# A change to a kernel

A Trainium2 kernel in raw Bass. Each change is traced through the code before it is run; then its result is given, and at the end why.

## The inputs

From the reference program:

~~~python
D_MODEL = 1024
BATCH = 1
SEQ = 512
DEPTH = 2
DEC_BATCH = 1
DEC_SEQ = 64
PAST_LEN = 256
CHUNK = 64
N_A = DEPTH // 2
N_B = DEPTH - N_A
A_HEADS = 16
Q_LORA = 384
KV_LORA = 256
NOPE_DIM = 64
ROPE_DIM = 32
V_DIM = 64
QK_DIM = NOPE_DIM + ROPE_DIM
ROPE_THETA = 10000.0
Q_BLOCK = 128
B_HEADS = 16
B_HEAD_DIM = D_MODEL // B_HEADS
LEFT_CHUNKS = 8
B_WINDOW = LEFT_CHUNKS * CHUNK
REL_CLIP = 128
P_HEADS = 8
N_KEYS = 128
N_EXPERTS = N_KEYS * N_KEYS
P_DKEY = 128
P_HALF = P_DKEY // 2
P_TOPK = 16
PEER_BLOCK = 128
NEG = -1e30
kernel_name = "yoco_mla_band_peer_stream_step"
_drawn_inputs = setup_inputs
def setup_inputs(seed: int = 0) -> dict:
    key = jax.random.key(seed)
    ks = iter(jax.random.split(key, 48))
    def nrm(shape, scale):
        return jax.random.normal(next(ks), shape, jnp.float32) * scale
    def gain(shape):
        return 1.0 + nrm(shape, 0.05)
    D = D_MODEL
    b_cache = min(B_WINDOW, PAST_LEN)
    return {
        "x_prompt": nrm((BATCH, SEQ, D), 1.0),
        "x_sample": nrm((DEC_BATCH, DEC_SEQ, D), 1.0),
        "c_prompt": nrm((BATCH, D), 1.0),
        "c_sample": nrm((DEC_BATCH, D), 1.0),
        "cache_a_ckv": nrm((N_A, DEC_BATCH, PAST_LEN, KV_LORA), 1.0),
        "cache_a_krope": nrm((N_A, DEC_BATCH, PAST_LEN, ROPE_DIM), 1.0),
        "cache_b_k": nrm((DEC_BATCH, b_cache, B_HEADS, B_HEAD_DIM), 1.0),
        "cache_b_v": nrm((DEC_BATCH, b_cache, B_HEADS, B_HEAD_DIM), 1.0),
        "ada_w": nrm((DEPTH, D, 6 * D), 0.5 * D ** -0.5),
        "ada_b": nrm((DEPTH, 6 * D), 0.02),
        "norm_mix_w": gain((DEPTH, D)),
        "norm_ffn_w": gain((DEPTH, D)),
        "a_w_in": nrm((N_A, D, Q_LORA + KV_LORA + ROPE_DIM), D ** -0.5),
        "a_q_lora_norm": gain((N_A, Q_LORA)),
        "a_kv_lora_norm": gain((N_A, KV_LORA)),
        "a_w_uq": nrm((N_A, Q_LORA, A_HEADS * QK_DIM), Q_LORA ** -0.5),
        "a_w_ukv": nrm((N_A, KV_LORA, A_HEADS * (NOPE_DIM + V_DIM)), KV_LORA ** -0.5),
        "a_q_norm": gain((N_A, QK_DIM)),
        "a_k_norm": gain((N_A, QK_DIM)),
        "a_w_o": nrm((N_A, A_HEADS * V_DIM, D), (A_HEADS * V_DIM) ** -0.5),
        "kv_ada_w": nrm((D, 2 * D), 0.5 * D ** -0.5),
        "kv_ada_b": nrm((2 * D,), 0.02),
        "kv_norm_w": gain((D,)),
        "b_w_kv": nrm((D, 2 * B_HEADS * B_HEAD_DIM), D ** -0.5),
        "b_k_norm": gain((B_HEAD_DIM,)),
        "b_w_q": nrm((N_B, D, B_HEADS * B_HEAD_DIM), D ** -0.5),
        "b_q_norm": gain((N_B, B_HEAD_DIM)),
        "b_rel_bias": nrm((N_B, B_HEADS, 2 * REL_CLIP + 1), 0.5),
        "b_w_o": nrm((N_B, B_HEADS * B_HEAD_DIM, D), (B_HEADS * B_HEAD_DIM) ** -0.5),
        "p_w_q": nrm((DEPTH, D, P_HEADS * P_DKEY), D ** -0.5),
        "p_subkeys": nrm((DEPTH, P_HEADS, 2, N_KEYS, P_HALF), P_HALF ** -0.5),
        "p_u": nrm((DEPTH, N_EXPERTS, D), D ** -0.5),
        "p_v": nrm((DEPTH, N_EXPERTS, D), P_HEADS ** -0.5),
    }
def setup_inputs(seed=0):
    import zlib
    import numpy as np
    out = dict(_drawn_inputs(seed))
    spreads = {}
    factors = {'cache_a_krope': 3.75,
     'norm_ffn_w': 2.802,
     'a_q_lora_norm': 8.0,
     'a_q_norm': 8.0,
     'a_k_norm': 8.0,
     'b_q_norm': 8.0,
     'b_rel_bias': 2.943}
    for name, (base, spread) in spreads.items():
        noise = np.random.default_rng([zlib.crc32(name.encode()), seed]).standard_normal(out[name].shape)
        drawn = base * np.exp(spread * noise) if base else spread * noise
        out[name] = __import__('jax').numpy.asarray(drawn.astype(out[name].dtype))
    for name, factor in factors.items():
        out[name] = (out[name] * factor).astype(out[name].dtype)
    return out
~~~

## The kernel

This version passes the check below. Parts that the changes do not touch are left out, as marked.

~~~python
from contextlib import ExitStack
import numpy as np
import concourse.bass as bass
from concourse import mybir
F32 = mybir.dt.float32
U32 = mybir.dt.uint32
ALU = mybir.AluOpType
ACT = mybir.ActivationFunctionType
AX = mybir.AxisListType
D = 1024
C = D // 128
SEQ = 512
DEC = 64
PAST = 256
CHUNK = 64
HEADS = 16
Q_LORA = 384
KV_LORA = 256
# ... lines 19 to 21 left out
QK = NOPE + ROPE
# ... lines 23 to 26 left out
PH = 8
NKEYS = 128
TOPK = 16
# ... lines 30 to 33 left out
TILES = 5
PT = SEQ // 128
ROWS = [128] * PT + [DEC]
# ... lines 37 to 51 stand in the diff
def build(nc, a, o):
    ctx = ExitStack()
    with ctx:
        def sb(name, n, parts=128, dt=F32):
            return ctx.enter_context(nc.sbuf_tensor(name, [parts, n], dt))
        sem_names = {}
        def sem(name):
            if name not in sem_names:
                sem_names[name] = ctx.enter_context(nc.semaphore(name))
# ... lines 61 to 67 stand in the diff
        kn_r = sb("kn_r", HEADS * QK)
        qT_r = sb("qT_r", HEADS * 128)
        hT_r = sb("hT_r", D)
        lat_r = sb("lat_r", LAT)
        latT_r = sb("latT_r", 5 * 128)
        ident = sb("ident", 128)
        zero = sb("zero", 1)
        eps = sb("eps", 1)
        rope = sb("rope", PT * ROPE)
        rows_r = sb("rows_r", Q_LORA + KV_LORA)
        qkw = sb("qkw", 2 * QK)
        modT = sb("modT", 2 * MODS * C)
        normw = sb("normw", 5 * C)
        gain = sb("gain", 2 * 5 * C)
        iota = sb("iota", TOPK)
# ... lines 83 to 90 stand in the diff
        xn = T1[:, 0:D]
        ada_bias = S[0:2, 0:MODS * D]
        ada_w = [W[:, b * 4096:(b + 1) * 4096].rearrange("p (c n) -> p c n", c=C) for b in range(4)]
        csT = cT[:, 2 * 2 * C:3 * 2 * C].rearrange("p (c s) -> p c s", s=2)
        w_in = W[:, 0:C * LAT].rearrange("p (c n) -> p c n", c=C)
        w_uq = W[:, C * LAT:C * LAT + 3 * HEADS * QK].rearrange("p (c n) -> p c n", c=3)
        w_oA = W[:, 9984:9984 + C * D].rearrange("p (c n) -> p c n", c=C)
        KTa = S[:, 0:HEADS * SEQ].rearrange("p (h s) -> p h s", h=HEADS)
        Va = S[:, 8192:8192 + 4 * D].rearrange("p (t n) -> p t n", t=4)
        w_ukv = S[:, 12288:16384].rearrange("p (c n) -> p c n", c=2)
# ... lines 101 to 116 left out
        strips = [S[:, 13824 + STRIP * b:13824 + STRIP * (b + 1)] for b in range(2)]
        biased = [S[:, 14848 + 512 * b:15360 + 512 * b] for b in range(2)]
        qTb = qT_r[:, 0:D].rearrange("p (c n) -> p c n", c=C)
        w_pq = w_q
        FT = 8192
        cand = W[:, FT:FT + 2048]
        hot = W[:, FT + 2048:FT + 4096]
        hrow = [W[:, FT + 4096 + D * b:FT + 4096 + D * (b + 1)] for b in range(2)]
        qsb = W[:, FT + 6144:FT + 7168]
        val = W[:, FT + 7168:FT + 7424].rearrange("p (g k) -> p g k", k=TOPK)
        ind = W[:, FT + 7424:FT + 7680].bitcast(U32).rearrange("p (g k) -> p g k", k=TOPK)
        indf = W[:, FT + 7680:FT + 7936].rearrange("p (g k) -> p g k", k=TOPK)
        best = W[:, FT + 7936:FT + 8064].rearrange("p (h k) -> p h k", k=TOPK)
# ... lines 130 to 142 stand in the diff
        gainv = gain[:, :].rearrange("p (s n c) -> p s n c", s=2, n=5)
        normv = normw[:, :].rearrange("p (n c) -> p n c", n=5)
        Gv = G[:, :].rearrange("p (s n) -> p s n", s=2)
# ... lines 146 to 152 left out
        norm_at = {x: i for i, x in enumerate(order)}
        KEYS_A = [("new", t) for t in range(PT)] + [("past", 0), ("past", 1), ("new", PT)]
        key_at = {x: i for i, x in enumerate(KEYS_A)}
# ... lines 156 to 175 stand in the diff
            def __call__(self, ins):
                self.n += 1
                ins.then_inc(self.sem, 1)
                self.eng.wait_ge(self.sem, self.n)
        block = ctx.enter_context(nc.Block())
        @block.sync
        def _(sp):
# ... lines 183 to 186 left out
            with sp.Fori(0, ADA_BLOCKS // 4) as r:
                for b in range(4):
                    sp.wait_ge(sem("ada_freed"), r * 4 + b + 1)
                    sp.dma_start(ada_w[b], a["ada_w"][bass.ds(r * 4 + b, 1), :, :].rearrange("a p (c n) -> (a p) c n", c=C)).then_inc(sem(f"ada_w{b}_loaded"), 16)
# ... lines 191 to 228 left out
            for layer in range(2):
                sp.wait_ge(sem("q_multiplied"), unit(layer, TILES - 1) + 1)
                load(w_pq, a["p_w_q"][layer].rearrange("(p c) n -> p c n", c=C), "w_pq_loaded")
                sp.wait_ge(sem("mixed"), unit(layer, TILES - 1) + 1)
# ... lines 233 to 240 left out
                sp.wait_ge(sem("experts_added"), unit(0, TILES - 1) + 1)
# ... lines 242 to 263 left out
            for t in range(TILES):
                sp.wait_ge(sem("experts_added"), unit(1, t) + 1)
# ... lines 266 to 272 left out
        def _(pe):
            nc_t = pe
# ... lines 275 to 288 left out
            def attention(layer, t):
# ... lines 290 to 326 left out
                for h in range(HEADS + 2):
                    if layer == 1 and t + 1 < TILES and h == AT_TURN:
                        if t:
                            pe.wait_ge(sem("mixed"), unit(1, t))
# ... lines 331 to 348 left out
            pe.sem_inc(sem("ada_freed"), 4)
# ... lines 350 to 357 left out
            def keys_A(kind, k):
                n = key_at[kind, k]
                r = ROWS[k] if kind == "new" else 128
                if kind == "past":
                    pe.wait_ge(sem("past_lat_loaded"), 32 * (k + 1))
                    pe.wait_ge(sem("keysT_copied"), n)
                    pe.wait_ge(sem("mixed"), PT)
# ... lines 365 to 380 left out
            for t in range(TILES):
# ... lines 382 to 389 left out
                if t:
                    pe.wait_ge(sem("mixed"), t)
# ... lines 392 to 416 left out
            def select(layer, t, part):
                r, u = 128, unit(layer, t)
                if part in (1, 2):
                    b = part - 1
                    pe.wait_ge(sem("w_pq_loaded"), 16 * (layer + 1))
                    for c in range(C):
                        ins = nc_t.matmul(P[0:r, b, :], hT[:, c, 0:r], w_pq[:, c, 512 * b:512 * b + 512], start=(c == 0), stop=(c == C - 1))
                    ins.then_inc(sem("pq_multiplied"), 1)
                    return
                if part == 3:
                    pe.wait_ge(sem("pq_copied"), u + 1)
                    pe.wait_ge(sem("h_row_ready"), u + 1)
                    for c in range(C):
                        ins = nc_t.transpose(P[:, 2 + c // 4, (c % 4) * 128:(c % 4) * 128 + r], qsb[0:r, c * 128:(c + 1) * 128], ident[0:r, 0:r])
# ... lines 431 to 436 stand in the diff
                                          qTp[64 * half:64 * half + 64, h, 0:r], skT[64 * half:64 * half + 64, h, :], start=True, stop=True,
                                          skip_group_check=True)
                    ins.then_inc(sem("key_scores_ready"), 1)
                    return
                turn_norm(f"ffn{layer}", t)
                pe.wait_ge(sem("hT_ready"), norm_at[f"ffn{layer}", t] + 1)
# ... lines 443 to 474 stand in the diff
                h = hT_odd if t % 2 else hT
                pe.wait_ge(sem("hT_ready"), norm_at["kv", t] + 1)
# ... lines 477 to 501 left out
            for t in range(TILES):
                r, u = ROWS[t], unit(1, t)
                pe.wait_ge(sem("q_normed"), u + 1)
                pe.wait_ge(sem("bkT_copied"), TILES)
                for c in range(C):
                    ins = nc_t.transpose(P[:, 2 + c // 4, (c % 4) * 128:(c % 4) * 128 + r], qn_r[0:r, c * 128:(c + 1) * 128], ident[0:r, 0:r])
# ... lines 508 to 511 left out
                attention(1, t)
                if t + 1 < TILES:
                    q_product_B(t + 1)
# ... lines 515 to 522 stand in the diff
            def squares(kind, t):
                r = ROWS[t]
                i = norm_at[kind, t]
# ... lines 526 to 528 left out
                done, count = {"mix0": ("mixed", PT if t == PT else 0), "ffn0": ("mixed", TILES), "kv": ("experts_added", t + 1),
                               "mix1": ("experts_added", TILES), "ffn1": ("mixed", 2 * TILES)}[kind]
                if count:
                    act.wait_ge(sem(done), count)
                step(act.activation(xn[0:r, :], xt[t][0:r, :], ACT.Square, accum_out=stat[0:r, 0:1]))
# ... lines 534 to 555 left out
            def keys_A(kind, k):
# ... lines 557 to 564 left out
                act.activation(T1[0:r, 512:1024], P[0:r, 5, :], ACT.Square).then_inc(sem("keys_squared"), 1)
# ... lines 566 to 569 left out
                act.copy(Va[0:r, vt, 512:1024], P[0:r, 7, :]).then_inc(sem("v_copied"), 1)
                act.wait_ge(sem("keys_squares_summed"), n + 1)
                act.activation(stat[0:r, 48:64], stat[0:r, 32:48], ACT.Sqrt, scale=1.0 / QK, bias=eps[0:r, :]).then_inc(sem("keys_rms"), 1)
            for t in range(TILES):
# ... lines 574 to 586 left out
                act.copy(latT[:, 3:5, 0:r], P[:, 7, 0:256].rearrange("p (c n) -> p c n", c=2)[:, :, 0:r]).then_inc(sem("latents_copied"), 1)
# ... lines 588 to 603 left out
            def select(layer, t, part):
                r, u = 128, unit(layer, t)
                if part == 0:
                    squares(f"ffn{layer}", t)
                    act.wait_ge(sem("h_turned_back"), u + 1)
                    for b in range(2):
                        ins = act.copy(hrow[u % 2][0:r, :].rearrange("n (p c) -> n c p", c=C)[:, 4 * b:4 * b + 4, :],
                                       P[0:r, 2 + b, :].rearrange("n (c p) -> n c p", c=4))
                    ins.then_inc(sem("h_row_ready"), 1)
                    return
                if part == 1:
                    return
                b = part - 2
                act.wait_ge(sem("pq_multiplied"), 2 * u + b + 1)
                ins = act.copy(qsb[0:r, 512 * b:512 * b + 512], P[0:r, b, :])
                if part == 2:
                    return
                ins.then_inc(sem("pq_copied"), 1)
                act.wait_ge(sem("pq_turned"), u + 1)
                for b in range(2):
                    ins = act.copy(qTp[:, 4 * b:4 * b + 4, 0:r], P[:, 2 + b, :].rearrange("p (c n) -> p c n", c=4)[:, :, 0:r])
                ins.then_inc(sem("pqT_copied"), 1)
# ... lines 626 to 654 stand in the diff
                if t + 1 < TILES:
                    squares("kv", t + 1)
                act.wait_ge(sem("k_multiplied"), t + 1)
                for b in range(2):
                    ins = act.activation(T1[0:r, 1024 + 512 * b:1536 + 512 * b], P[0:r, b, :], ACT.Square)
# ... lines 660 to 664 left out
                for b in range(2):
                    ins = act.copy(v[0:r, 512 * b:512 * b + 512], P[0:r, 2 + b, :])
                ins.then_inc(sem("bv_copied"), 1)
            def q_squares_B(t):
                r, u = ROWS[t], unit(1, t)
                act.wait_ge(sem("q_multiplied"), u + 1)
                if t >= 2:
                    act.wait_ge(sem("mixed"), u - 1)
# ... lines 673 to 679 left out
            for t in range(TILES):
                r, u = ROWS[t], unit(1, t)
                act.wait_ge(sem("q_turned"), u + 1)
                for b in range(2):
                    ins = act.copy(qTb[:, 4 * b:4 * b + 4, 0:r], P[:, 2 + b, :].rearrange("p (c n) -> p c n", c=4)[:, :, 0:r])
                ins.then_inc(sem("qT_copied"), 1)
                attention(1, t)
                copy_heads(u, r)
                if t + 1 < TILES:
                    q_squares_B(t + 1)
# ... lines 690 to 697 stand in the diff
            row_sum = stat[:, 32:48]
            def bc(ap, shape):
                return ap.to_broadcast(shape)
            def normalise(kind, t):
                divide(kind, t)
                modulate(kind, t)
            def divide(kind, t):
                r, i = ROWS[t], norm_at[kind, t]
                dve.wait_ge(sem("rms_ready"), i + 1)
                step(dve.reciprocal(stat[0:r, 6:7], stat[0:r, 1:2]))
                dve.tensor_scalar(xn[0:r, :], xt[t][0:r, :], stat[0:r, 6:7], None, ALU.mult).then_inc(sem("xn_ready"), 1)
            def modulate(kind, t):
                r, s, i = ROWS[t], seq_of(t), norm_at[kind, t]
# ... lines 711 to 731 left out
            def add_mixed(layer, t):
# ... lines 733 to 738 left out
                ins.then_inc(sem("mixed"), 1)
                dve.wait_ge(sem("mixed"), u + 1)
            def attention(layer, t):
                r, nk, bl = ROWS[t], keys_of(t), blocks_of(t)
                def largest(h):
# ... lines 744 to 752 left out
                    off = STRIP - nk if t < PT else 128
                    dve.wait_ge(sem(f"strip{m % 2}_loaded"), 16 * (m // 2 + 1))
                    dve.tensor_tensor_reduce(biased[n % 2][0:r, 0:nk], P[0:r, n % 2, 0:nk], strips[m % 2][0:r, off:off + nk], -1.0, -LOWEST,
                                             ALU.add, ALU.min, peak).then_inc(sem("max_ready"), 1)
# ... lines 757 to 792 left out
            dve.tensor_tensor(csT, cT[:, 0:2 * C].rearrange("p (s c) -> p c s", s=2),
                              cT[:, 2 * C:4 * C].rearrange("p (s c) -> p c s", s=2), ALU.mult).then_inc(sem("c_ready"), 1)
            dve.wait_ge(sem("bias_loaded"), 16)
            dve.sem_inc(sem("mods_summed"), 4)
            with dve.Fori(0, ADA_BLOCKS // 4) as g:
                for b in range(4):
                    dve.wait_ge(sem("ada_freed"), g * 4 + (b + 5))
                    row = ada_bias[:, bass.ds((g * 4 + b) * ADA_BLOCK, ADA_BLOCK)]
                    dve.tensor_tensor(row, P[0:2, b, :], row, ALU.add).then_inc(sem("mods_summed"), 1)
# ... lines 802 to 807 left out
            def keys_A(kind, k):
# ... lines 809 to 817 left out
                dve.tensor_scalar(stat[0:r, 32:48], stat[0:r, 32:48], stat[0:r, 7:8], None, ALU.add).then_inc(sem("keys_squares_summed"), 1)
# ... lines 819 to 839 left out
            for t in range(TILES):
# ... lines 841 to 859 left out
                dve.tensor_reduce(stat[0:r, 32:48], qT_r[0:r, 0:HEADS * QK].rearrange("p (h e) -> p h e", h=HEADS), AX.X, ALU.add).then_inc(sem("q_squares_summed"), 1)
# ... lines 861 to 872 left out
            def top16(r, src, values, indices, length, spare):
                step(dve.max(values[:, 0:8], src))
                dve.max_index(indices[:, 0:8], values[:, 0:8], src)
                step(dve.match_replace(spare, values[:, 0:8], src, LOWEST))
                step(dve.max(values[:, 8:16], spare))
                step(dve.max_index(indices[:, 8:16], values[:, 8:16], spare))
            def choose_heads(layer, t, heads):
                r, u = 128, unit(layer, t)
                dve.wait_ge(sem("key_scores_ready"), u + 1)
                for h in heads:
                    for g in (2 * h, 2 * h + 1):
                        src = P[0:r, score_bank[2 * (h // 4) + g % 2], (h % 4) * 128:(h % 4) * 128 + 128]
                        top16(r, src, val[0:r, g, :], ind[0:r, g, :], NKEYS, rest[0:r, 0:NKEYS])
                    cd = cand[0:r, h * 256:(h + 1) * 256]
                    step(dve.tensor_tensor(cd.rearrange("p (a b) -> p a b", a=TOPK),
# ... lines 888 to 896 stand in the diff
                ch = cand[0:r, lo * 256:hi * 256].rearrange("p (g k j) -> p g k j", g=n, k=TOPK)
                ht = hot[0:r, lo * 256:hi * 256].rearrange("p (g k j) -> p g k j", g=n, k=TOPK)
                pk = pick[0:r, :, at].bitcast(U32)
                pf = pos[0:r, lo:hi, :].rearrange("p h k -> p (h k)")
                dve.tensor_scalar(pk[:, 0, :], pf, 4, None, ALU.logical_shift_right)
                step(dve.tensor_scalar(pk[:, 1, :], pf, 15, None, ALU.bitwise_and))
                dve.tensor_copy(pick[0:r, :, at], pk)
                step(dve.tensor_copy(indf[0:r, 2 * lo:2 * hi, :], ind[0:r, 2 * lo:2 * hi, :]))
                for x in range(2):
                    tab = indf[0:r, 2 * lo + x:2 * hi:2, :].unsqueeze(2)
                    step(dve.tensor_tensor(ch.rearrange("p g k j -> p (g k) j"),
                                           bc(iota[0:r, :].unsqueeze(1), [r, n * TOPK, TOPK]),
                                           bc(pick[0:r, x, at].unsqueeze(2), [r, n * TOPK, TOPK]), ALU.is_equal))
# ... lines 910 to 919 stand in the diff
                for p, e, off, every in parts:
# ... lines 921 to 978 stand in the diff
                dve.wait_ge(sem(squares), n + 1)
                dve.tensor_reduce(stat[0:r, 32:48], T1[0:r, D:2 * D].rearrange("p (h e) -> p h e", h=HEADS), AX.X, ALU.add).then_inc(sem(summed), 1)
                dve.wait_ge(sem(rms), n + 1)
                step(dve.reciprocal(stat[0:r, 48:64], stat[0:r, 48:64]))
                for b in range(2):
                    ins = dve.tensor_tensor(dst[0:r, 512 * b:512 * b + 512].rearrange("p (h e) -> p h e", h=8),
                                            P[0:r, banks + b, :].rearrange("p (h e) -> p h e", h=8),
                                            bc(stat[0:r, 48 + 8 * b:56 + 8 * b].unsqueeze(2), [r, 8, BD]), ALU.mult)
                step(ins)
                x = dst[0:r, 0:D].rearrange("p (h e) -> p h e", h=HEADS)
                return dve.tensor_tensor(x, x, bc(w[0:r, :].unsqueeze(1), [r, HEADS, BD]), ALU.mult)
            dve.wait_ge(sem("bqk_loaded"), 16)
            step(dve.tensor_scalar(rows_r[:, 0:BD], rows_r[:, 0:BD], float(BD) ** -0.5, None, ALU.mult))
            normalise("kv", 0)
            for t in range(TILES):
# ... lines 994 to 998 left out
                head_norm(r, 0, kn_r, rows_r[:, BD:2 * BD], "bk_squared", "bk_squares_summed", "bk_rms", t).then_inc(sem("bk_normed"), 1)
                dve.wait_ge(sem("bk_turned"), t + 1)
                kt, at = (KTp, 128 * t) if t < PT else (KTs, PAST)
                for b in range(2):
                    ins = dve.tensor_copy(kt[:, 4 * b:4 * b + 4, at:at + r], P[:, 4 + b, :].rearrange("p (c n) -> p c n", c=4)[:, :, 0:r])
                ins.then_inc(sem("bkT_copied"), 1)
            def q_norm_B(t):
                head_norm(ROWS[t], 0, qn_r, rows_r[:, 0:BD], "q_squared", "q_squares_summed", "q_rms", unit(1, t)).then_inc(sem("q_normed"), 1)
            normalise("mix1", 0)
# ... lines 1008 to 1012 left out
                    q_norm_B(t + 1)
                add_mixed(1, t)
# ... lines 1015 to 1039 stand in the diff
    build(nc, ins, outs)
def kernel(x_prompt, x_sample, c_prompt, c_sample, cache_a_ckv, cache_a_krope, cache_b_k, cache_b_v,
           ada_w, ada_b, norm_mix_w, norm_ffn_w, a_w_in, a_q_lora_norm, a_kv_lora_norm, a_w_uq, a_w_ukv,
# ... lines 1043 to 1050 left out
    rope = np.concatenate([np.cos(ang), np.sin(ang)], axis=1).astype(np.float32)
# ... lines 1052 to 1062 left out
    arrays = {
# ... lines 1064 to 1077 left out
        "ident": np.eye(128, dtype=np.float32), "iota": np.tile(np.arange(TOPK, dtype=np.float32), (128, 1)),
# ... lines 1079 to 1091 left out
~~~

## The check

Each version is built for the chip and then run in the instruction-level simulator with its race detector on. The run must end, and the outputs must be finite and agree with the reference within bounds. A version can fail by a data race, a semaphore race, a deadlock, NaN or inf, wrong values, a read of memory that it has not written, or a refusal by the build. The simulator fills memory that was never written with NaN and refuses most reads of bytes that still belong to an earlier tile. The race detector takes semaphore waits and drains, with what follows from them, as order. Queue order serves between TensorE's matmuls and transposes, except in the row-tile case below; on another engine it does not order a compute instruction's write after an earlier compute instruction's read, whatever the distance. It also counts as data races, when nothing orders them, two engines on one PSUM bank and 32-partition quadrant, reads included; two matmuls from different row tiles of one tiling mode into one bank and quadrant; and two Pool instructions in which different Q7 cores both read or both write the same 16 partitions, the cores being counted from each operand's start partition. A wait on an engine's compute instruction covers its earlier compute instructions. Most reads of SBUF or PSUM bytes last written under another tensor's name are refused, padding included.

## Change 1, to the kernel above

~~~diff
--- before.py
+++ after.py
@@ -37,15 +37,12 @@
 MODS = 14
 ADA_BLOCK = 512
 ADA_BLOCKS = MODS * D // ADA_BLOCK
-SLOTS = 8
-GROUP = 2
-GROUPS = SLOTS // GROUP
+U_SLOTS = 5
+V_SLOTS = 9
+STRIDE = 32
 EXPERTS = PH * TOPK
-SEGMENTS = [[1, 1, 1, 1, 1, 1, 1, 1, 2, 2, 2, 2]] * PT + [[1, 1, 1, 1, 4]]
-STEPS = [sum(x) for x in SEGMENTS]
-assert STEPS == [EXPERTS // SLOTS] * PT + [EXPERTS // SLOTS // 2]
-FIRST = [3] * PT + [4]
-SELECT_AT = 4
+COLS = [EXPERTS] * PT + [EXPERTS // 2]
+FIRST = 4
 STRIP = 512
 def seq_of(t):
     return 0 if t < PT else 1
@@ -61,7 +58,7 @@
             return sem_names[name]
         X = sb("X", TILES * D)
         G = sb("G", 2 * D)
-        S = sb("S", SLOTS * 2 * D)
+        S = sb("S", 16384 + STRIDE)
         W = sb("W", 18176)
         T1 = sb("T1", 2048)
         qn_r = sb("qn_r", HEADS * QK)
@@ -83,8 +80,6 @@
         masks = sb("masks", 128 + CHUNK)
         stat = sb("stat", 64)
         cT = sb("cT", 3 * 2 * C)
-        dots = sb("dots", 4 * SLOTS)
-        stage = sb("stage", SLOTS, dt=U32)
         P = ctx.enter_context(nc.psum_tensor("P", [128, 8, 512], F32))
         xt = [X[:, t * D:(t + 1) * D] for t in range(TILES)]
         hT = hT_r[:, :].rearrange("p (c n) -> p c n", c=C)
@@ -130,13 +125,20 @@
         pos = W[:, FT + 8064:FT + 8192].bitcast(U32).rearrange("p (h k) -> p h k", k=TOPK)
         rest = W[:, FT + 8192:FT + 8448]
         pick = W[:, FT + 8448:FT + 8704].rearrange("p (x k) -> p x k", x=2)
-        diag = W[:, FT + 8704:FT + 9728].rearrange("p (j n) -> p j n", j=SLOTS)
+        dots = [W[:, FT + 8704 + 128 * b:FT + 8832 + 128 * b] for b in range(2)]
+        chosen = W[:, FT + 8960:FT + 9088]
+        expertT = [W[:, FT + 9088 + 128 * b:FT + 9216 + 128 * b].bitcast(U32) for b in range(3)]
+        active = W[:, FT + 9472:FT + 9600]
+        weight = W[:, FT + 9600:FT + 9728]
         expert = [W[:, FT + 9728 + 128 * b:FT + 9856 + 128 * b].bitcast(U32) for b in range(2)]
         gate = [lat_r[:, 128 * b:128 * b + 128] for b in range(2)]
         soft = lat_r[:, 256:384]
         qTp = qTb
         skT = qn_r[:, 0:D].rearrange("p (h k) -> p h k", h=PH)
-        slot = [S[:, 2 * D * b:2 * D * (b + 1)] for b in range(SLOTS)]
+        u_slot = [S[:, D * b:D * (b + 1)] for b in range(4)] + [T1[:, D:2 * D]]
+        v_slot = [S[:, D * b:D * (b + 1)] for b in range(4, 12)] + [kn_r[:, 0:D]]
+        spread = S[:, 12 * D:12 * D + STRIDE * (128 + 1)]
+        spread_at = spread.rearrange("p (m x) -> p m x", m=STRIDE)
         score_bank = [0, 1, 4, 5]
         Y = P[:, 6:8, :]
         modTv = modT[:, :].rearrange("p (s j c) -> p s j c", s=2, j=MODS)
@@ -156,20 +158,20 @@
         mod_dram = nc.dram_tensor("mod_scratch", (2, MODS, D), F32).ap()
         def unit(layer, t):
             return layer * TILES + t
-        def segments_of(t):
-            return [(k, sum(SEGMENTS[t][:k]), n) for k, n in enumerate(SEGMENTS[t])]
-        def first_step(layer, t):
-            return layer * sum(STEPS) + sum(STEPS[:t])
-        def second_start(t):
-            return FIRST[t] * STEPS[t] // PH
+        def u_at(u):
+            return u // TILES * sum(COLS) + sum(COLS[:u % TILES])
+        def v_at(u):
+            return u // TILES * sum(ROWS) + sum(ROWS[:u % TILES])
+        def groups_before(at):
+            u = 0
+            while v_at(u + 1) <= at:
+                u += 1
+            return STRIDE * u + (at - v_at(u)) // (ROWS[u % TILES] // STRIDE)
         def keys_of(t):
             return 128 * (t + 1) if t < PT else PAST + DEC
         def blocks_of(t):
             n = keys_of(t)
             return [min(128, n - s) for s in range(0, n, 128)]
-        def wait_alone(eng, name, value, passed):
-            eng.wait_ge(sem(name), value)
-            eng.sem_inc(sem(passed), 1)
         class Chain:
             def __init__(self, eng, name):
                 self.eng, self.sem, self.n = eng, sem(name), 0
@@ -431,6 +433,8 @@
                     ins.then_inc(sem("pq_turned"), 1)
                     pe.wait_ge(sem("pqT_copied"), u + 1)
                     pe.wait_ge(sem("skT_loaded"), 16 * (layer + 1))
+                    if t:
+                        pe.wait_ge(sem("expertsT_ready"), u)
                     for g in range(2 * PH):
                         h, half = g // 2, g % 2
                         ins = nc_t.matmul(P[0:r, score_bank[2 * (h // 4) + g % 2], (h % 4) * 128:(h % 4) * 128 + 128],
@@ -443,32 +447,62 @@
                 for c in range(C):
                     ins = nc_t.transpose(P[0:r, 2 + c // 4, (c % 4) * 128:(c % 4) * 128 + 128], hT[:, c, 0:r], ident[:, :])
                 ins.then_inc(sem("h_turned_back"), 1)
-            def experts(layer, t):
-                r, u = ROWS[t], unit(layer, t)
+            def turn_experts(layer, t):
+                u, n = unit(layer, t), COLS[t]
+                pe.wait_ge(sem("experts_chosen"), 2 * u + 2)
+                pe.wait_ge(sem("heads_chosen"), u + 1)
+                if t < PT:
+                    ins = nc_t.transpose(P[:, 4, 0:128], chosen[:, 0:128], ident[:, :])
+                else:
+                    for i in range(2):
+                        at = slice(64 * i, 64 * i + 64)
+                        ins = nc_t.matmul(P[at, 4 + i, 0:64], chosen[at, 0:64], ident[at, at], start=True, stop=True, skip_group_check=True)
+                ins.then_inc(sem("experts_turned"), 1)
+            def turn_weights(layer, t):
+                u = unit(layer, t)
+                pe.wait_ge(sem("weights_ready"), u + 1)
                 if u:
-                    pe.wait_ge(sem("experts_added"), u)
+                    pe.wait_ge(sem("weights_spread"), u)
+                if t < PT:
+                    ins = nc_t.transpose(P[:, 3, 0:128], weight[:, 0:128], ident[:, :])
+                else:
+                    for i in range(2):
+                        at = slice(64 * i, 64 * i + 64)
+                        ins = nc_t.matmul(P[at, 2 + i, 0:64], weight[at, 0:64], ident[at, at], start=True, stop=True, skip_group_check=True)
+                ins.then_inc(sem("weights_turned"), 1)
+            def add_values(layer, t, m):
+                u, js = unit(layer, t), ROWS[t] // STRIDE
+                for j in range(js):
+                    at = v_at(u) + m * js + j
+                    pe.wait_ge(sem(f"v{at % V_SLOTS}_gathered"), 16 * (at // V_SLOTS + 1))
                 for b in range(2):
-                    nc_t.matmul(Y[0:r, b, :], ident[:, 0:r], zero[:, 0:1].to_broadcast([128, 512]), start=True, stop=False, skip_group_check=True)
-                for seg, start, steps in segments_of(t):
-                    base = first_step(layer, t) + start
-                    with pe.Fori(0, steps) as i:
-                        for q in range(GROUPS):
-                            wait_alone(pe, "weights_spread", i * GROUPS + (GROUPS * base + q + 1), "pe_passed")
-                            for j in range(GROUP):
-                                for b in range(2):
-                                    ins = nc_t.matmul(Y[0:r, b, :], diag[:, GROUP * q + j, 0:r], slot[GROUP * q + j][:, D + 512 * b:D + 512 * b + 512],
-                                                      start=False, stop=False, skip_group_check=True)
-                            ins.then_inc(sem("slots_free"), 1)
-                    if SELECT_AT <= seg < SELECT_AT + 4 and t + 1 < TILES:
-                        select(layer, t + 1, seg - SELECT_AT)
-                for b in range(2):
-                    ins = nc_t.matmul(Y[0:r, b, :], ident[:, 0:r], zero[:, 0:1].to_broadcast([128, 512]), start=False, stop=True, skip_group_check=True)
-                ins.then_inc(sem("experts_summed"), 1)
-            pe.sem_inc(sem("slots_free"), GROUPS)
+                    for j in range(js):
+                        at = v_at(u) + m * js + j
+                        ins = nc_t.matmul(Y[32 * j:32 * j + 32, b, :], spread[:, 128 * m + 32 * j:128 * m + 32 * j + 32],
+                                          v_slot[at % V_SLOTS][:, 512 * b:512 * b + 512],
+                                          start=(m == 0), stop=(m == STRIDE - 1), skip_group_check=True)
+                ins.then_inc(sem("values_added"), 1)
+            def experts(layer):
+                for t in range(TILES + 1):
+                    if t == 0:
+                        turn_experts(layer, 0)
+                        for part in range(4):
+                            select(layer, 1, part)
+                    else:
+                        u = unit(layer, t - 1)
+                        turn_weights(layer, t - 1)
+                        pe.wait_ge(sem("weights_spread"), u + 1)
+                        if u:
+                            pe.wait_ge(sem("experts_added"), u)
+                        for m in range(STRIDE):
+                            add_values(layer, t - 1, m)
+                            if t + 1 < TILES and m in (2, 6, 8, 10):
+                                select(layer, t + 1, (2, 6, 8, 10).index(m))
+                    if t + 1 < TILES:
+                        turn_experts(layer, t + 1)
             for part in range(4):
                 select(0, 0, part)
-            for t in range(TILES):
-                experts(0, t)
+            experts(0)
             turn_norm("kv", 0)
             for t in range(TILES):
                 r = ROWS[t]
@@ -515,8 +549,7 @@
                 out_product(1, t)
             for part in range(4):
                 select(1, 0, part)
-            for t in range(TILES):
-                experts(1, t)
+            experts(1)
         @block.scalar
         def _(act):
             step = Chain(act, "act_steps")
@@ -626,29 +659,39 @@
             def choose_exp(layer, t, group):
                 r, u = 128, unit(layer, t)
                 act.wait_ge(sem("best_shifted"), 2 * u + group + 1)
-                sf = soft[0:r, 0:FIRST[t] * TOPK] if group == 0 else soft[0:r, FIRST[t] * TOPK:]
+                sf = soft[0:r, 0:FIRST * TOPK] if group == 0 else soft[0:r, FIRST * TOPK:]
                 act.activation(sf, sf, ACT.Exp).then_inc(sem("best_exp"), 1)
-            def experts(layer, t):
-                r, u = 128, unit(layer, t)
-                for seg, start, steps in segments_of(t):
-                    base = first_step(layer, t) + start
-                    with act.Fori(0, steps) as i:
-                        for q in range(GROUPS):
-                            act.wait_ge(sem("dots_ready"), i * GROUPS + (GROUPS * base + q + 1))
-                            act.activation(dots[0:r, SLOTS + GROUP * q:SLOTS + GROUP * (q + 1)], dots[0:r, GROUP * q:GROUP * (q + 1)],
-                                           ACT.Gelu_apprx_tanh).then_inc(sem("gelu_ready"), 1)
-                    if seg == (3 if t < PT else 2):
-                        choose_exp(layer, t, 1)
+            def weigh(layer, t):
+                u, n = unit(layer, t), COLS[t]
+                act.wait_ge(sem("dots_done"), u_at(u) + n)
+                if u:
+                    act.wait_ge(sem("weights_ready"), u)
+                act.activation(active[:, 0:n], dots[u % 2][:, 0:n], ACT.Gelu_apprx_tanh).then_inc(sem("gelu_ready"), 1)
+                act.wait_ge(sem("weights_turned"), u + 1)
+                act.wait_ge(sem("spread_zeroed"), layer + 1)
+                if u:
+                    act.wait_ge(sem("values_added"), STRIDE * u)
+                if t < PT:
+                    ins = act.copy(spread_at[:, :, 0:128:32], P[:, 3, 0:128].rearrange("p (j m) -> p m j", m=STRIDE))
+                else:
+                    for i in range(2):
+                        at = slice(64 * i, 64 * i + 64)
+                        ins = act.copy(spread_at[at, :, 0:64:32], P[at, 2 + i, 0:64].rearrange("p (j m) -> p m j", m=STRIDE))
+                ins.then_inc(sem("weights_spread"), 1)
+            def experts(layer):
+                choose_exp(layer, 0, 1)
+                for t in range(TILES + 1):
+                    if t:
+                        weigh(layer, t - 1)
                     if t + 1 < TILES:
-                        if SELECT_AT <= seg < SELECT_AT + 4:
-                            select(layer, t + 1, seg - SELECT_AT)
-                        if seg == 10:
-                            choose_exp(layer, t + 1, 0)
+                        for part in range(4):
+                            select(layer, t + 1, part)
+                        choose_exp(layer, t + 1, 0)
+                        choose_exp(layer, t + 1, 1)
             for part in range(4):
                 select(0, 0, part)
             choose_exp(0, 0, 0)
-            for t in range(TILES):
-                experts(0, t)
+            experts(0)
             squares("kv", 0)
             for t in range(TILES):
                 r = ROWS[t]
@@ -690,8 +733,7 @@
             for part in range(4):
                 select(1, 0, part)
             choose_exp(1, 0, 0)
-            for t in range(TILES):
-                experts(1, t)
+            experts(1)
         @block.vector
         def _(dve):
             step = Chain(dve, "dve_steps")
@@ -888,9 +930,11 @@
                                            bc(val[0:r, 2 * h, :].unsqueeze(2), [r, TOPK, TOPK]),
                                            bc(val[0:r, 2 * h + 1, :].unsqueeze(1), [r, TOPK, TOPK]), ALU.add))
                     top16(r, cd, best[0:r, h, :], pos[0:r, h, :], 256, rest[0:r, :])
+                    if h == PH - 1:
+                        dve.sem_inc(sem("heads_chosen"), 1)
             def decode(layer, t, group):
                 r, u = 128, unit(layer, t)
-                lo, hi = ((0, FIRST[t]), (FIRST[t], PH))[group]
+                lo, hi = ((0, FIRST), (FIRST, PH))[group]
                 n, at = hi - lo, slice(lo * TOPK, hi * TOPK)
                 sf = soft[0:r, at].rearrange("p (h k) -> p h k", h=n)
                 dve.tensor_tensor(sf, best[0:r, lo:hi, :], bc(best[0:r, lo:hi, 0:1], [r, n, TOPK]), ALU.subtract).then_inc(sem("best_shifted"), 1)
@@ -910,10 +954,15 @@
                     step(dve.tensor_tensor(ht, ch, bc(tab, [r, n, TOPK, TOPK]), ALU.mult))
                     step(dve.tensor_reduce(hsum[0:r, x, at], ht.rearrange("p g k j -> p (g k) j"), AX.X, ALU.add))
                 parts = [(0, 128, 0, 1)] if t < PT else [(0, DEC, 0, 2), (DEC, 2 * DEC, 1, 2)]
+                if u and group == 0:
+                    dve.wait_ge(sem("experts_turned"), u)
                 for p, e, off, every in parts:
-                    dve.scalar_tensor_tensor(expert[u % 2][p:e, lo * TOPK // every:hi * TOPK // every],
-                                             hsum[p:e, 0, lo * TOPK + off:hi * TOPK:every], float(NKEYS),
-                                             hsum[p:e, 1, lo * TOPK + off:hi * TOPK:every], ALU.mult, ALU.add)
+                    ins = dve.scalar_tensor_tensor(chosen[p:e, lo * TOPK // every:hi * TOPK // every],
+                                                   hsum[p:e, 0, lo * TOPK + off:hi * TOPK:every], float(NKEYS),
+                                                   hsum[p:e, 1, lo * TOPK + off:hi * TOPK:every], ALU.mult, ALU.add)
+                step(ins)
+                mine = slice(lo * TOPK // every, hi * TOPK // every)
+                dve.tensor_scalar(expert[u % 2][:, mine], chosen[:, mine], 2.0, None, ALU.mult).then_inc(sem("experts_chosen"), 1)
                 dve.wait_ge(sem("best_exp"), 2 * u + group + 1)
                 step(dve.tensor_reduce(stat[0:r, 24:24 + n], sf, AX.X, ALU.add))
                 step(dve.reciprocal(stat[0:r, 24:24 + n], stat[0:r, 24:24 + n]))
@@ -921,58 +970,75 @@
                     ins = dve.tensor_tensor(gate[u % 2][p:e, lo * TOPK // every:hi * TOPK // every].rearrange("p (h k) -> p h k", h=n),
                                             soft[p:e, at].rearrange("p (h k) -> p h k", h=n)[:, :, off:TOPK:every],
                                             bc(stat[p:e, 24:24 + n].unsqueeze(2), [e - p, n, TOPK // every]), ALU.mult)
-                ins.then_inc(sem("experts_chosen"), 1)
-                dve.wait_ge(sem("experts_chosen"), 2 * u + group + 1)
+                step(ins)
             hsum = lat_r[:, 384:640].rearrange("p (x k) -> p x k", x=2)
-            def experts(layer, t):
+            def dot(layer, t, j):
+                u = unit(layer, t)
+                at = u_at(u) + j
+                b = at % U_SLOTS
+                dve.wait_ge(sem(f"u{b}_gathered"), 16 * (at // U_SLOTS + 1))
+                dve.tensor_tensor_reduce(u_slot[b], u_slot[b], hrow[u % 2][:, :], 1.0, 0.0,
+                                         ALU.mult, ALU.add, dots[u % 2][:, j:j + 1]).then_inc(sem("dots_done"), 1)
+            def list_rows(layer, t):
+                u = unit(layer, t)
+                dve.wait_ge(sem("experts_turned"), u + 1)
+                if t < PT:
+                    ins = dve.tensor_scalar(expertT[u % 3][:, 0:128], P[:, 4, 0:128], 2.0, 1.0, ALU.mult, ALU.add)
+                else:
+                    for i in range(2):
+                        at = slice(64 * i, 64 * i + 64)
+                        ins = dve.tensor_scalar(expertT[u % 3][at, 0:64], P[at, 4 + i, 0:64], 2.0, 1.0, ALU.mult, ALU.add)
+                ins.then_inc(sem("expertsT_ready"), 1)
+            def weigh(layer, t):
+                u, n = unit(layer, t), COLS[t]
+                dve.wait_ge(sem("gelu_ready"), u + 1)
+                if u:
+                    dve.wait_ge(sem("weights_turned"), u)
+                dve.tensor_tensor(weight[:, 0:n], active[:, 0:n], gate[u % 2][:, 0:n], ALU.mult).then_inc(sem("weights_ready"), 1)
+            def add_experts(layer, t):
                 r, u, s = ROWS[t], unit(layer, t), seq_of(t)
-                pattern = ident if t < PT else both
-                for seg, start, steps in segments_of(t):
-                    base = first_step(layer, t) + start
-                    with dve.Fori(0, steps) as i:
-                        for q in range(GROUPS):
-                            for b in range(GROUP * q, GROUP * (q + 1)):
-                                dve.wait_ge(sem(f"rows{b}_gathered"), i * 16 + 16 * (base + 1))
-                                ins = dve.tensor_tensor_reduce(slot[b][:, 0:D], slot[b][:, 0:D], hrow[u % 2][:, :], 1.0, 0.0,
-                                                               ALU.mult, ALU.add, dots[:, b:b + 1])
-                            ins.then_inc(sem("dots_ready"), 1)
-                            nth = i * GROUPS + (GROUPS * base + q + 1)
-                            dve.wait_ge(sem("gelu_ready"), nth)
-                            wts = dots[:, 2 * SLOTS + GROUP * q:2 * SLOTS + GROUP * (q + 1)]
-                            dve.tensor_tensor(wts, dots[:, SLOTS + GROUP * q:SLOTS + GROUP * (q + 1)],
-                                              gate[u % 2][:, bass.ds(i * SLOTS + (start * SLOTS + GROUP * q), GROUP)],
-                                              ALU.mult).then_inc(sem("weights_ready"), 1)
-                            dve.wait_ge(sem("weights_ready"), nth)
-                            dve.tensor_tensor(diag[:, GROUP * q:GROUP * (q + 1), 0:r], bc(pattern[:, 0:r].unsqueeze(1), [128, GROUP, r]),
-                                              bc(wts.unsqueeze(2), [128, GROUP, r]), ALU.mult).then_inc(sem("weights_spread"), 1)
-                    own = ((3, 4), (5, 6), (7,)) if t < PT else ((4, 5), (6, 7))
-                    if seg < len(own):
-                        choose_heads(layer, t, own[seg])
-                    elif seg == len(own):
-                        decode(layer, t, 1)
-                    elif t + 1 < TILES:
-                        if seg == SELECT_AT:
-                            normalise(f"ffn{layer}", t + 1)
-                        elif seg in (8, 9):
-                            choose_heads(layer, t + 1, ((0, 1), range(2, FIRST[t + 1]))[seg - 8])
-                        elif seg == 10:
-                            decode(layer, t + 1, 0)
-                dve.wait_ge(sem("experts_summed"), u + 1)
+                dve.wait_ge(sem("values_added"), STRIDE * (u + 1))
                 if t == 0:
                     dve.wait_ge(sem("gate_rows_loaded"), 32 * (2 * layer + 2))
                 step(dve.tensor_tensor(hot[0:r, 0:D].rearrange("p (b n) -> p b n", b=2), Y[0:r, :, :],
                                        Gv[0:r, s, :].rearrange("p (b n) -> p b n", b=2), ALU.mult))
                 dve.tensor_tensor(xt[t][0:r, :], xt[t][0:r, :], hot[0:r, 0:D], ALU.add).then_inc(sem("experts_added"), 1)
-            both = rows_r[:, 128:128 + DEC]
+            def experts(layer, t):
+                for j in range(COLS[t]):
+                    dot(layer, t, j)
+                    if t == 0:
+                        if j in (2, 6, 10, 14):
+                            choose_heads(layer, 0, (FIRST + j // 4,))
+                        elif j == 18:
+                            decode(layer, 0, 1)
+                        elif j == 22:
+                            list_rows(layer, 0)
+                        elif j == 24:
+                            normalise(f"ffn{layer}", 1)
+                    elif j == 0:
+                        list_rows(layer, t)
+                    elif j == 1:
+                        weigh(layer, t - 1)
+                    elif j == 3 and t >= 2:
+                        add_experts(layer, t - 2)
+                    elif j == 8 and t + 1 < TILES:
+                        normalise(f"ffn{layer}", t + 1)
+                    if t + 1 < TILES:
+                        if j in range(40, 40 + 9 * PH, 9):
+                            choose_heads(layer, t + 1, ((j - 40) // 9,))
+                        elif j == 74:
+                            decode(layer, t + 1, 0)
+                        elif j == 110:
+                            decode(layer, t + 1, 1)
             def mixer(layer):
-                if layer == 0:
-                    step(dve.tensor_tensor(both, ident[:, 0:DEC], ident[:, DEC:2 * DEC], ALU.add))
                 normalise(f"ffn{layer}", 0)
-                choose_heads(layer, 0, range(FIRST[0]))
+                choose_heads(layer, 0, range(FIRST))
                 decode(layer, 0, 0)
                 for t in range(TILES):
                     experts(layer, t)
-                    dve.wait_ge(sem("experts_added"), unit(layer, t) + 1)
+                weigh(layer, PT)
+                add_experts(layer, PT - 1)
+                add_experts(layer, PT)
             mixer(0)
             dve.wait_ge(sem("experts_added"), TILES)
             def head_norm(r, banks, dst, w, squares, summed, rms, n):
@@ -1015,25 +1081,38 @@
             mixer(1)
         @block.gpsimd
         def _(pool):
+            def gather_u(layer, t, j):
+                u = unit(layer, t)
+                at = u_at(u) + j
+                if at >= U_SLOTS:
+                    pool.wait_ge(sem("dots_done"), at - U_SLOTS + 1)
+                table = a[f"uv{layer}"].rearrange("e (x n) -> (e x) n", x=2)
+                pool.indirect_dma_start(u_slot[at % U_SLOTS], None, table,
+                                        bass.IndirectOffsetOnAxis(ap=expert[u % 2][:, j:j + 1], axis=0)).then_inc(sem(f"u{at % U_SLOTS}_gathered"), 16)
+            def gather_v(layer, t, i):
+                u, js = unit(layer, t), ROWS[t] // STRIDE
+                at = v_at(u) + i
+                n = STRIDE * (i % js) + i // js
+                if at >= V_SLOTS:
+                    pool.wait_ge(sem("values_added"), groups_before(at - V_SLOTS) + 1)
+                table = a[f"uv{layer}"].rearrange("e (x n) -> (e x) n", x=2)
+                pool.indirect_dma_start(v_slot[at % V_SLOTS], None, table,
+                                        bass.IndirectOffsetOnAxis(ap=expertT[u % 3][:, n:n + 1], axis=0)).then_inc(sem(f"v{at % V_SLOTS}_gathered"), 16)
             for layer in range(2):
-                for t in range(TILES):
-                    r, u = 128, unit(layer, t)
-                    table = a[f"uv{layer}"]
-                    for seg, start, steps in segments_of(t):
-                        base = first_step(layer, t) + start
-                        if start in (0, second_start(t)):
-                            pool.wait_ge(sem("experts_chosen"), 2 * u + 1 + (start > 0))
-                        with pool.Fori(0, steps) as i:
-                            for q in range(GROUPS):
-                                nth = i * GROUPS + (GROUPS * base + q + 1)
-                                wait_alone(pool, "slots_free", nth, "pool_passed")
-                                cols = slice(GROUP * q, GROUP * (q + 1))
-                                pool.tensor_copy(stage[0:r, cols], expert[u % 2][0:r, bass.ds(i * SLOTS + (start * SLOTS + GROUP * q), GROUP)])\
-                                    .then_inc(sem("indices_staged"), 1)
-                                wait_alone(pool, "indices_staged", nth, "pool_passed")
-                                for b in range(GROUP * q, GROUP * (q + 1)):
-                                    pool.indirect_dma_start(slot[b][0:r, :], None, table,
-                                                            bass.IndirectOffsetOnAxis(ap=stage[0:r, b:b + 1], axis=0)).then_inc(sem(f"rows{b}_gathered"), 16)
+                pool.wait_ge(sem("mixed"), unit(layer, TILES - 1) + 1)
+                pool.memset(spread, 0.0).then_inc(sem("spread_zeroed"), 1)
+                for t in range(TILES + 1):
+                    us = COLS[t] if t < TILES else 0
+                    vs = ROWS[t - 1] if t else 0
+                    for j in range(max(us, vs)):
+                        if t and j == 0:
+                            pool.wait_ge(sem("expertsT_ready"), unit(layer, t - 1) + 1)
+                        for i in range(us * j // max(us, vs), us * (j + 1) // max(us, vs)):
+                            if i in (0, us // 2):
+                                pool.wait_ge(sem("experts_chosen"), 2 * unit(layer, t) + (1 if i == 0 else 2))
+                            gather_u(layer, t, i)
+                        if j < vs:
+                            gather_v(layer, t - 1, j)
 def program(nc, ins, outs):
     ins = {k: nc.dram_tensor(f"in_{k}", v, F32, kind="ExternalInput").ap() for k, v in ins.items()}
     outs = {k: nc.dram_tensor(f"out_{k}", v, F32, kind="ExternalOutput").ap() for k, v in outs.items()}
~~~

### Trace

1. The diff, hunk by hunk.
 - Constants: `U_SLOTS = 5`, `V_SLOTS = 9`, `STRIDE = 32`, `COLS`, `FIRST = 4` replace segments.
 - `S` grows by 32 floats; tensors `dots` and `stage` go.
 - `W` views: `dots`, `chosen`, three `expertT`, `active`, `weight` replace `diag`.
 - `u_slot` lies in `S` and `T1[:, D:2D]`, `v_slot` in `S` and `kn_r`, `spread` in `S` 12288 to 16416.
 - `u_at`, `v_at`, `groups_before` count; `wait_alone` goes.
 - PE: one wait in `select`, transposes to banks 4/5 and 3 (2/3 for the last tile), `add_values` to banks 6 and 7.
 - ACT: `weigh` writes `active`, then `spread`; `choose_exp` moves.
 - DVE: bare `heads_chosen`, `chosen` and `expert`, `dot`, `list_rows`, `weigh`, `add_experts`, a new schedule.
 - Pool: `memset` of `spread`, separate u and v gathers.

2. Layout. FT is 8192. `dots` takes FT+8704 to 8960, `chosen` to 9088, `expertT` to 9472, `active` to 9600, `weight` to 9728, then `expert` to 9984, which is 18176, the size of `W`. `spread` is 32*129 = 4128 floats and ends at 16416, the size of `S`. `S` adds 128 bytes; `dots` and `stage` gave back 160. Nothing overlaps.

3. Does the skewed spread put each weight in the right column? ACT writes token 32j+m at 129m+32j. PE reads 128m+32j for 32 columns, so that word is column m of the window. Another m' would need 128m'+32j' in the same 32-block, which forces m'=m; the rest stay zero from `memset`. The last window ends at 128*31+96+32 = 4096. The output `Y[32 * j:32 * j + 32, b, :]` has M=32 and starts on a legal column tile, K=128. `start=(m == 0)` clears one quadrant of one bank, so the four j groups do not clear each other, as the Trainium skill's PSUM page states.

4. Do gathers match? At i, j = i % js and m = i // js, and `n = STRIDE * (i % js) + i // js` is 32j+m. `add_values` uses `v_at(u) + m * js + j`, the same index. Table rows are 2e for u and 2e+1 for v: `expert` multiplies by 2, `list_rows` by 2 plus 1. For the last tile, `chosen[64i:64i+64]` times the identity leaves columns on partitions 64i and up, with even picks in one half and odd picks in the other, as `weight` has them.

5. Slot reuse. `gather_u` at 5 waits for `dots_done` 1, at 575 for 571: dot at-5 is done. `gather_v` at 9 waits `groups_before(0)+1` = 1; at 512 (tile 4, js 2), at-9 = 503, tile 3, (503-384)//4 = 29, 96+29+1 = 126, which is group 29 of tile 3. Each slot has one semaphore and one DMA in flight, so partial counts cannot mix.

6. Could tile 4 starve? There u index i is issued at j=2i+1. PE starts group 0 only after `experts_added` from DVE's j==3, needing u3 at j=7. Only v0 to v6 go before it, and nine slots hold them without PE. In ordinary tiles u3 precedes v3. No cycle there.

7. Could selection starve? DVE calls `choose_heads` at j=40 after 41 dots; key scores come after PE group 10, needing v43, and Pool issues u43 first, which waits `dots_done` 39. That is met. PE's m=2 select needs `normalise` at j=8; groups 0 to 2 need v11 and u11, whose wait is for 7 dots. ACT's `weigh(t-1)` precedes its `select(t+1)`; it needs `weights_turned`, which PE issues before group 0, and `values_added` only of earlier tiles. Tile 0: heads at j=2 to 14, decode at 18, list at 22 after PE's `turn_experts`, normalise at 24, all before PE's `select(1)` needs them. Heads at 40 to 103 bracket the decodes at 74 (heads 0 to 3 by 67) and 110. This closes.

8. PSUM banks. Bank 4: `turn_experts` waits `heads_chosen`, so DVE's score reads are past. Is the bare `dve.sem_inc` early? The last instruction of `top16` is a `step`, so DVE has waited for it, and with it all earlier reads. Key scores rewrite bank 4 after `expertsT_ready`. Bank 3: `turn_weights` follows `pqT_copied`, and later selects follow `weights_spread` u+1. Banks 6 and 7: PE waits `experts_added` u.

9. Row tiles for the last tile: 64-row halves go to banks 4 and 5, or 2 and 3. Key-score halves use 0, 4 and 1, 5, so row tile 0 owns 4 and row tile 1 owns 5. Among these halves no bank is shared by two row tiles.

10. Single buffers. `chosen` is rewritten after `experts_turned` u; `weight` after `weights_turned` u; `active` after `weights_ready` u; `spread` after `values_added` 32u. `expertT[u % 3]` is rewritten at tile u's j==0 (at 22 for tile 0), while `add_experts(u-3)` already waited for all values of tile u-3. `hrow` two tiles back: ACT waits `dots_done` in `weigh(t-1)` before `select(t+1)`. `dots[u % 2]`: DVE passed `gelu_ready` before the parity returns. `expert[u % 2]`: DVE has waited on every u gather of tile u-2.

11. Is `hot` raced by the closing pair `add_experts(layer, PT - 1)` and `add_experts(layer, PT)`? The first's final add reads `hot` unwaited and the second writes it; DVE queue order would not serve. But the second waits `values_added` 32(u+1), whose PE instructions follow `pe.wait_ge(sem("experts_added"), u)`. That orders the read first. Inside tiles 0 to 3, stepped instructions lie between.

12. Pool start. `mixed` of the last tile follows attention's reads of `S`, `T1` and `kn_r` as far as printed. ACT waits `spread_zeroed`, and PE inherits it. After layer 0, DVE reaches `kv` only past the last `add_experts`, so `kn_r`, `T1` and `S` are rewritten later. `xn` for `kv` is written by ACT after its own ffn4 work, covered by `h_turned_back`. SP lines 233 to 240 and DVE's `modulate` are not printed; normalise(t+1) at least follows a wait for tile t's key scores.

13. Operands. `list_rows` reads one PSUM tensor and writes SBUF; Pool touches no PSUM; the ACT copy has matching [128, 32, 4] shapes. The two-input DVE operations start both inputs in one quadrant.

14. Forecast: no fault found in the printed lines. The riskiest access is the closing rewrite of `hot` and `Y`, closed by PE's `experts_added` wait; the tightest schedule is tile 4's nine v slots against u3. What remains open is unprinted lines. The version is expected to pass.

Verdict before the run: it passes the check (chance of passing: 79 in 100).

### Result

The version passed the check. It also gave the right result on a Trainium2 chip.

## Why change 1 passed

A near version failed with a data race:

~~~text
PsumBankConflict: PSUM bank conflict (core 0): DVE READ(P) and the earlier PE WRITE(P) both use PSUM bank 6, partitions 0-31, and nothing orders them: the earlier instruction is PE instruction #2609 and engine DVE is only synchronized with PE instructions through #2600.
Prior Instruction I-3805 :  PE Matmult wait:S[v7_gathered]>=912 out=[dt.float32@P_set+3072:[[4096, 32], [1, 512]]] in=[dt.float32@S_set+8192:[[16416, 128], [1, 512]], dt.float32@S_set+16256:[[16416, 128], [1, 32]]] start_tensor_calc=False stop_tensor_calc=True tile_size=(128, 32) tile_position=(0, 0) 
[cut]
~~~

From that version to this one:

~~~diff
--- before.py
+++ after.py
@@ -499,5 +499,4 @@
                             if t + 1 < TILES and m in (2, 6, 8, 10):
                                 select(layer, t + 1, (2, 6, 8, 10).index(m))
-                        pe.sem_inc(sem("experts_summed"), 1)
                     if t + 1 < TILES:
                         turn_experts(layer, t + 1)
@@ -672,5 +671,5 @@
                 act.wait_ge(sem("spread_zeroed"), layer + 1)
                 if u:
-                    act.wait_ge(sem("experts_summed"), u)
+                    act.wait_ge(sem("values_added"), STRIDE * u)
                 if t < PT:
                     ins = act.copy(spread_at[:, :, 0:128:32], P[:, 3, 0:128].rearrange("p (j m) -> p m j", m=STRIDE))
@@ -999,5 +998,5 @@
             def add_experts(layer, t):
                 r, u, s = ROWS[t], unit(layer, t), seq_of(t)
-                dve.wait_ge(sem("experts_summed"), u + 1)
+                dve.wait_ge(sem("values_added"), STRIDE * (u + 1))
                 if t == 0:
                     dve.wait_ge(sem("gate_rows_loaded"), 32 * (2 * layer + 2))
~~~

The easiest place to break was the hand-over of `Y` from PE to DVE. `add_experts` reads `Y[0:r, :, :]` after `dve.wait_ge(sem("values_added"), STRIDE * (u + 1))`. That count is raised by `ins.then_inc(sem("values_added"), 1)` on each group's last matmul, 32 per tile. It is an engine-attached increment, which fires on completion, and matmuls complete in order, so all of banks 6 and 7 is written.

The near version waited on `experts_summed`, raised by a bare `pe.sem_inc` after the loop. The message says DVE was synchronised with PE only through #2600 while #2609 wrote bank 6. #2609 is a last-group matmul: `S_set+16256` is 12288 + 128*31, `stop_tensor_calc=True`, and `v7_gathered` at 912 = 16*57 means gather 56*9 + 7 = 511, the end of tile 3 in layer 0. The DVE reader is not named; likely it is the `Y` read of `add_experts`.

The deciding rule is on the Trainium skill's PSUM page: a sequencer-only increment can fire while the matmul is in flight. ACT's rewrite of `spread` took the same replacement wait; no run shows a race there.

The bare `dve.sem_inc(sem("heads_chosen"), 1)` is safe because `top16` ends in a `step`, which waits for completion.

The trace in hindsight. The replacement wait was touched in step 10 ("`spread` after `values_added` 32u") and step 11 (the second `add_experts` "waits `values_added` 32(u+1)"), but neither tested that the increment hangs on the last matmul rather than on the sequencer. Step 8 applied that test to `heads_chosen` only, and for banks 6 and 7 closed just the rewrite side. The recounted slot, window and schedule numbers hold: 571, 126, 4096, v43 against 39 dots. Step 12 rested on left-out lines (SP loads, `modulate`, attention's last reads); the pass settles those for the checker, and the chip run gave the right result.

To carry over. When a change replaces a handshake around PSUM accumulation, check that the semaphore the reader waits on is incremented by the last matmul itself, by a later compute instruction of its engine, or by another engine that has first waited for one of these; a bare `sem_inc` after it signals dispatch, unless the engine has first waited for its own work or drained.
